# A change to a kernel

A Trainium2 kernel in raw Bass. Each change is traced through the code before it is run; then its result is given, and at the end why.

## The inputs

From the reference program:

~~~python
D_MODEL = 1024
BATCH = 1
SEQ = 1024
DEPTH = 2
DEC_BATCH = 8
DEC_SEQ = 1
PAST_LEN = 1024
PAGE_SIZE = 128
N_A = DEPTH // 2
N_B = DEPTH - N_A
M_HEADS = 4
M_DK = 128
M_DV = 256
M_CHUNK = 64
M_IN = 2 * M_HEADS * M_DK + 2 * M_HEADS * M_DV + 2 * M_HEADS
D_FF = 2816
CONV_W = 3
MLA_HEADS = 16
Q_LORA = 384
KV_LORA = 256
QK_NOPE = 64
QK_ROPE = 32
V_HEAD = 64
ROPE_THETA = 10000.0
Q_BLOCK = 128
ATT_SCALE = (QK_NOPE + QK_ROPE) ** -0.5
EPS = 1e-6
kernel_name = 'yoco_mlstm_mla_convffn_adaln_step'
~~~

The reference program's inputs, by name, type and shape:

~~~text
x_prompt: float32 [1, 1024, 1024]
x_sample: float32 [8, 1, 1024]
state_mlstm_C: float32 [1, 8, 4, 128, 256]
state_mlstm_n: float32 [1, 8, 4, 128]
state_mlstm_m: float32 [1, 8, 4]
state_conv: float32 [2, 8, 2, 2816]
cache_ckv: float32 [80, 128, 256]
cache_kpe: float32 [80, 128, 32]
page_table: int32 [8, 8]
c_prompt: float32 [1, 1024]
c_sample: float32 [8, 1024]
g_norm1: float32 [2, 1024]
g_norm2: float32 [2, 1024]
w_ada: float32 [2, 1024, 6144]
b_ada: float32 [2, 6144]
w_up: float32 [2, 1024, 5632]
w_conv: float32 [2, 3, 2816]
b_conv: float32 [2, 2816]
w_down: float32 [2, 2816, 1024]
w_m_in: float32 [1, 1024, 3080]
b_m_gates: float32 [1, 8]
g_m_head: float32 [1, 4, 256]
w_m_out: float32 [1, 1024, 1024]
g_kv_in: float32 [1024]
w_ada_kv: float32 [1024, 2048]
b_ada_kv: float32 [2048]
w_dkv: float32 [1024, 288]
g_kv: float32 [256]
w_uk: float32 [256, 16, 64]
w_uv: float32 [256, 16, 64]
w_dq: float32 [1, 1024, 384]
g_q: float32 [1, 384]
w_uq: float32 [1, 384, 1536]
w_o: float32 [1, 1024, 1024]
g_final: float32 [1024]
~~~

## The kernel

This version passes the check below. Parts that the changes do not touch are left out, as marked.

~~~python
from contextlib import ExitStack, contextmanager
import concourse.bass as bass
from concourse import mybir
F32 = mybir.dt.float32
F32R = mybir.dt.float32r
I32 = mybir.dt.int32
ALU = mybir.AluOpType
ACT = mybir.ActivationFunctionType
AX = mybir.AxisListType
P = 128
D = 1024
KT = D // P
SEQ = 1024
NS = 8
NT = SEQ + NS
# ... lines 16 to 18 left out
DV = 256
NCK = SEQ // P
NF = 2816 // P
EPS = 1e-6
MH = 16
KVL = 256
ATT_SCALE = float(64 + 32) ** -0.5
# ... lines 26 to 29 left out
G_HEAD, GPH = 4, 3
G_FF = G_HEAD + GPH * HEADS
U_GATES = 0
U_HEAD, UPH = 1, 8
# ... lines 34 to 42 left out
T_HEAD, TPH = 3, 22
# ... lines 44 to 100 left out
class Steps:
    def __init__(self, eng, sem):
        self.eng, self.sem, self.base, self.k, self.i, self.per = eng, sem, 0, 0, None, 0
    def done(self, ins):
        ins.then_inc(self.sem, 1)
        self.k += 1
    def sync(self):
        at = self.base + self.k
        self.eng.wait_ge(self.sem, at if self.i is None else self.i * self.per + at)
    def link(self, ins):
        self.done(ins)
        self.sync()
    @contextmanager
    def loop(self, start, end, per):
        self.base += self.k - start * per
        self.k, self.per = 0, per
        with self.eng.Fori(start, end) as i:
            self.i = i
            yield i
            assert self.k == per, (self.k, per)
        self.base += end * per
# ... lines 122 to 125 left out
def program(nc, t, ctx):
# ... lines 127 to 133 left out
    def flat(T, n, off=0):
        o = 1536 * (T % 2) + off
        return psf[:, o:o + n]
# ... lines 137 to 162 left out
    ident = R("ident", [P, P])
    ones = R("ones", [P, P])
# ... lines 165 to 172 left out
    nbuf_m = R("norm_buf_m", [P, 4160])
# ... lines 174 to 179 left out
    hs = R("h_tokens", [P, NCK, DV + 1])
    o_va = R.at
    va = R("v_aug", [P, NCK, DV + 1])
    o_bc = R.at
    bc = R("row_bcast", [P, 2, NT])
    cs = R("state_s", [P, NS, DV])
    caug = R("state_p", [P, DV + 1])
    ns_ = R("n_s", [P, NS])
    bs = R("emn_s", [P, NS])
# ... lines 189 to 191 left out
    kiw, prod = R("kiw", [P, NS]), R("prod", [P, NS])
    vs = R("v_rows", [NS, DV])
    sd, sh, sq2 = R("s_den", [P, 2, NS]), R("s_h", [P, 2, NS]), R("s_sq", [P, 2, NS])
    sv, hv, hd = R("s_var", [P, 2, NS]), R("h_var", [P, 3, NCK]), R("h_den", [P, 2, NCK])
# ... lines 196 to 199 left out
    rstd_m = Region(o_bc)("rstd_m", [P, NT])
    Q = Region(o_pair)
    g_, li, lf, m_ = (Q(n, [HEADS, NT]) for n in ("gate_g", "gate_li", "gate_lf", "gate_m"))
    Q = Region(o_hs)
    t3 = Q("gate_cols", [96, SEQ])
    rows = Q("gate_rows", [HEADS, 3, NT])
    Q = Region(o_bc + 4128)
    b_ = Q("gate_b", [HEADS, NT])
    Q = Region(o_bc + 8256)
    reset = Q("gate_reset", [HEADS, SEQ])
# ... lines 210 to 217 stand in the diff
             m=m_, b=b_, t3=t3, rows=rows, reset=reset, tmp=tmp,
             act_per=22, dve_per=PER["dve_m"])
    B0 = dict(hnh=hnh_m, hnl=hnl_m, acc=acc_m, rstd=rstd_m,
              sq=nbuf_m[:, 0:2048].rearrange("p (j n) -> p j n", j=2),
              xr=nbuf_m[:, 0:2048].rearrange("p (j n) -> p j n", j=2),
              hf=nbuf_m[:, 2048:4096].rearrange("p (j n) -> p j n", j=2))
    R = Region(LIMIT - 2 * 4 * KT * P)
    hi.append(R("w_hi2", [P, KT, P], F32R))
    lo.append(R("w_lo2", [P, KT, P], F32R))
    R = Region(o_va)
# ... lines 228 to 232 left out
    araw0 = Region(BASE)("ada_raw_start", [P, 4 * G_HEAD, KT, P])
    def ffn_buffers(n):
        R = Region(BASE)
        d = {}
        d["hnh"], d["hnl"] = R(f"hn_head_f{n}", [P, KT, NT], F32R), R(f"hn_rest_f{n}", [P, KT, NT], F32R)
# ... lines 238 to 275 left out
    BL = dict(hnh=hn_L[0], hnl=hn_L[1], acc=acc_l, rstd=rstd_l,
# ... lines 277 to 345 left out
    dve_step = sem("dve_step")
    full = sem("full")
# ... lines 348 to 364 left out
    samp_pe = sem("samp_pe")
    samp_dve = sem("samp_dve")
# ... lines 367 to 370 left out
    hs_ready = sem("hs_ready")
    hho_ready = sem("hho_ready")
    qw_ready = sem("qw_ready")
    dm_ready = sem("dm_ready")
    decay_ready = sem("decay_ready")
    cs_scaled = sem("cs_scaled")
    samp_var = sem("samp_var")
    samp_dev = sem("samp_dev")
# ... lines 379 to 422 left out
    a0_loaded = [sem(f"a0_loaded{g}") for g in range(G_HEAD)]
    free = [sem("free0"), sem("free1")]
    kv_loaded = [sem(f"kv_loaded{j}") for j in range(4)]
    A = Steps(nc.scalar, act_step)
    def fl(eng, T, i=0, tper=0):
        eng.wait_ge(full, T + 1 + i * tper)
    def ev(eng, T, i=0, tper=0):
        eng.wait_ge(free[T % 2], T // 2 + 1 + i * (tper // 2))
    def take(T, i=0, tper=0):
        if not (isinstance(i, int) and T // 2 + i * (tper // 2) == 0):
            nc.tensor.wait_ge(free[T % 2], T // 2 + i * (tper // 2))
    def load_unit(u, i=0, per=0, n=KT):
        if not (isinstance(i, int) and u + i * per < 2):
            nc.sync.wait_ge(w_split, u - 1 + i * per)
        at = u + i * per
        nc.sync.dma_start(raw[u % 2][:, 0:n, :], t["w_units"][bass.ds(at, 1), :, 0:n, :]
                          .rearrange("a p k c -> p (a k) c")).then_inc(w_loaded[u % 2], 16)
    def split_unit(u, i, per, free_fill, tper, n=KT):
        pool, s = nc.gpsimd, ring(u + per)
        pool.wait_ge(w_loaded[u % 2], (u // 2 + 1) * 16 + i * (per // 2 * 16))
        if free_fill is not None:
            fl(pool, free_fill, i, tper)
        pool.tensor_tensor(hi[s][:, 0:n, :], raw[u % 2][:, 0:n, :],
                           ones[:, :].unsqueeze(1).to_broadcast([P, n, P]), ALU.mult).then_inc(w_head, 1)
        pool.wait_ge(w_head, u + 1 + i * per)
        pool.tensor_tensor(lo[s][:, 0:n, :], raw[u % 2][:, 0:n, :], hi[s][:, 0:n, :].bitcast(F32),
                           ALU.subtract).then_inc(w_split, 1)
    def ring(u):
        if u < U_FF0:
            return [0, 1, 0, 1, 0, 0, 1, 0, 3][0 if u == U_GATES else 1 + (u - U_HEAD) % UPH]
        return (u - U_FF0) % 3
    def load_ada(u, i=0, per=0):
        if not (isinstance(i, int) and u + i * per < 4 * G_HEAD + 2):
            nc.sync.wait_ge(a_used, u - 1 + i * per)
        at = u + i * per
        nc.sync.dma_start(araw[u % 2][:, :, :], t["ada_units"][bass.ds(at, 1)]
                          .rearrange("a p k c -> p (a k) c")).then_inc(a_loaded[u % 2], 16)
    def pe_ada_units(g, parts, bank, i=0, per=0, before=None):
        pe = nc.tensor
        if 0 in parts and before is not None:
            pe.wait_ge(a_free, before + i * per)
        for a in parts:
            pe.wait_ge(a_loaded[a % 2], (2 * (g - G_HEAD) + a // 2 + 1) * 16 + i * (per * 32))
            pe_ada_unit(a, bank, araw[a % 2][:, :, :]).then_inc(a_used, 1)
    def pe_ada_unit(a, bank, w):
        for k in range(2):
            kt = 2 * a + k
            q = 32 * (kt % 4)
            mm = nc.tensor.matmul(ps[q:q + 32, bank, :], sc[:, kt * NC9:kt * NC9 + 32],
                                  w[:, 4 * k:4 * k + 4, :].rearrange("p q c -> p (q c)"),
                                  start=(kt < 4), stop=(kt >= 4))
# ... lines 474 to 481 left out
    def dve_ada_rows(g, bank, i=0, per=0):
        nc.vector.wait_ge(a_used, 4 * g + 4 + i * (per * 4))
        nc.vector.tensor_copy(ada_rows[g >= G_FF - 1][:, bank - 6, :], ps[:, bank, :]).then_inc(a_rows, 1)
    def pe_ada_turn(g, bank, i=0, per=0):
        pe = nc.tensor
        pe.wait_ge(a_rows, g + 1 + i * per)
# ... lines 488 to 491 left out
    def dve_ada(g, bank, i=0, per=0):
        dve = nc.vector
        dve.wait_ge(a_turned, g + 1 + i * per)
        at = 4 * g + i * (4 * per)
        dve.tensor_tensor(mod[:, bass.ds(at, 4), :],
                          ps[:, bank, 0:4 * NC9].rearrange("p (n c) -> p n c", c=NC9),
                          b_ada[:, bass.ds(at, 4)].unsqueeze(2).to_broadcast([P, 4, NC9]),
                          ALU.add).then_inc(a_free, 1)
    def products(out, wh, wl, xh, xl, cols, first, last):
        for p_, (w, v) in enumerate(((wh, xh), (wh, xl), (wl, xh))):
            for c, (a, b) in enumerate(cols):
                mm = nc.tensor.matmul(out(c), w, v[:, a:b], start=(first and p_ == 0),
# ... lines 504 to 510 stand in the diff
        for kt in range(KT):
            if wait_k is not None:
                pe.wait_ge(hn_ready, wait_k + kt)
            mm = products(lambda c: slot(T)[:, c, :], hi[s][:, kt, :], lo[s][:, kt, :],
# ... lines 515 to 520 stand in the diff
        pe.wait_ge(w_split, u + 2)
        for g in range(2):
            take(T + g)
        for kt in range(KT):
            pe.wait_ge(hn_ready, wait_k + max(kt, samples))
            for g in range(2):
                mm = products(lambda c: slot(T + g)[:, c, :], hi[s[g]][:, kt, :], lo[s[g]][:, kt, :],
                              xh[:, kt, :], xl[:, kt, :], THIRDS, kt == 0, kt == KT - 1)
                if kt == KT - 1:
                    mm.then_inc(full, 1)
    def pe_down(us, i, per, T, tper, tiles, tile_ready=None):
        nc.tensor.wait_ge(w_split, us[-1] + 1 + i * per)
        for m in range(KT):
            take(T + m, i, tper)
            for j, (u, (xh, xl)) in enumerate(zip(us, tiles)):
                if m == 0 and tile_ready is not None:
                    tile_ready(j)
                mm = products(lambda c: slot(T + m)[:, c, :], hi[ring(u + per)][:, m, :],
                              lo[ring(u + per)][:, m, :], xh, xl, THIRDS, j == 0, j == len(us) - 1)
            mm.then_inc(full, 1)
    def dve_add_down(T, i, tper, gate, tmp):
        dve = nc.vector
        for m in range(KT):
            fl(dve, T + m, i, tper)
# ... lines 545 to 552 left out
            dve.tensor_tensor(tmp[:, m, :], v[:, 2, SEQ - 2 * CH:CH], mod[:, gate + m, 1:NC9],
                              ALU.mult).then_inc(free[(T + m) % 2], 1)
        ev(dve, T + KT - 1, i, tper)
        dve.tensor_tensor(x[:, :, SEQ:NT], x[:, :, SEQ:NT], tmp[:, :, :], ALU.add)\
           .then_inc(x_done, 1)
    def act_squares(n, x_final, B):
        act = nc.scalar
        for k in range(KT):
            x_final(k)
            used = 6 * n + (0 if k < 2 else max(1, k - 2))
            if used:
                act.wait_ge(sq_used, used)
# ... lines 565 to 584 left out
    def pe_total(n, r, T, B):
        pe = nc.tensor
        pe.wait_ge(sq_used, 6 * n + 6)
        take(T)
        for a, b in SUMS[:2]:
            pe.matmul(flat(T, b - a, a), ones[:, :], B["acc"][:, a:b], start=True, stop=False)
        pe.wait_ge(sq_ready, 9 * n + 8)
        for a, b in SUMS[:2]:
            pe.matmul(flat(T, b - a, a), ones[:, :], B["sq"][:, 1, a:b], start=False, stop=True)
        pe.wait_ge(ss_ready, r + 1)
        pe.matmul(flat(T, NS, SEQ), ones[:, :], B["acc"][:, SEQ:NT], start=True, stop=True)\
          .then_inc(full, 1)
    def act_rstd(T, width, dst):
        act = nc.scalar
        A.link(act.activation(ln_now[:, :], ones[:, 0:1], ACT.Ln))
        fl(act, T)
        A.link(act.activation(dst, flat(T, NT), ACT.Ln, scale=1.0 / width, bias=eps[:, 0:1]))
        act.activation(dst, dst, ACT.Exp, scale=-0.5).then_inc(free[T % 2], 1)
    def dve_norm_out(n, T, gain, scale_tile, shift_tile, B, S, used=None, keep=False, between=None):
        dve = nc.vector
        hnh, hnl, xr, hf, rstd = B["hnh"], B["hnl"], B["xr"], B["hf"], B["rstd"]
        S.done(dve.scalar_tensor_tensor(amul[:, :, :], mod[:, scale_tile:scale_tile + KT, :], 1.0,
                                        gn[:, gain, :].unsqueeze(2).to_broadcast([P, KT, NC9]),
                                        ALU.add, ALU.mult))
        if not keep:
            ev(dve, T)
        for k in range(KT + 1):
# ... lines 612 to 616 left out
            if k == (1 if used is None else 4):
                S.link(dve.tensor_tensor(nsm[:, :, :], x[:, :, SEQ:NT],
                                         rstd[:, SEQ:NT].unsqueeze(1).to_broadcast([P, KT, NS]), ALU.mult))
# ... lines 620 to 622 left out
                if used is not None:
                    fl(dve, used)
                    between()
                S.link(dve.tensor_copy(hnh[:, :, SEQ:NT], nsm[:, :, :]))
                dve.tensor_tensor(hnl[:, :, SEQ:NT], nsm[:, :, :], hnh[:, :, SEQ:NT].bitcast(F32),
                                  ALU.subtract).then_inc(hn_ready, 1)
            if k:
                dve.wait_ge(hf_ready, 8 * n + k)
                dve.tensor_tensor(hnl[:, k - 1, 0:SEQ], hf[:, (k - 1) % 2, :],
                                  hnh[:, k - 1, 0:SEQ].bitcast(F32), ALU.subtract)\
                   .then_inc(hn_ready, 1)
    def act_norm_out(n, shift_tile, B, used=None):
        act = nc.scalar
        for k in range(KT):
            if used is not None and k < KT - 1:
                act.wait_ge(hn_used, k + 1)
            elif used is not None:
                fl(act, used)
            act.wait_ge(xr_ready, 8 * n + k + 1)
            if k >= 2:
                act.wait_ge(hn_ready, 9 * n + k - (used is not None and k <= 4))
# ... lines 644 to 647 left out
            act.activation(B["hnh"][:, k, 0:SEQ], B["hf"][:, k % 2, :], ACT.Copy).then_inc(hf_ready, 1)
# ... lines 649 to 651 left out
    def sp_ffn(U, ada, l, F):
        def adas(u, i=0):
            if ada is not None:
# ... lines 655 to 658 left out
        if ada is not None:
            adas(4 * ada)
        fl(nc.sync, (T_N1, T_N3)[l])
# ... lines 662 to 665 left out
        if ada is not None:
            adas(4 * (ada + 1))
        with nc.sync.Fori(1, 11) as i:
            for k in range(6):
                load_unit(U + 4 - 6 + k, i, 6)
                if ada is not None and k in (2, 5):
# ... lines 672 to 684 left out
    def pe_ffn(n, U, T, F, ada):
        pe = nc.tensor
        hnh, hnl, hh, hl = F["hnh"], F["hnl"], F["hh"], F["hl"]
# ... lines 688 to 694 left out
        if ada is not None:
            pe_ada_units(ada + 1, range(2, 4), 7)
        if ada is not None:
# ... lines 698 to 700 left out
        def down(i, per, tper, U2, T2):
            pe.wait_ge(h_ready, base + 2 * i)
            pe_down([U2, U2 + 1], i, per, T2, tper, [(hh[:, f, :], hl[:, f, :]) for f in range(2)])
        with pe.Fori(1, 11) as i:
            for g in range(2):
                pe_up(U + 4 + g - 6, i, 6, T + 4 + g - 12, 12, hnh, hnl)
            if ada is not None:
                pe_ada_units(ada + 2 - 1, range(2), 6, i, 1, ada + 2 - 1)
            down(i, 6, 12, U + 6 - 6, T + 6 - 12)
            if ada is not None:
                pe_ada_units(ada + 2 - 1, range(2, 4), 6, i, 1)
            for g in range(2):
                pe_up(U + 8 + g - 6, i, 6, T + 14 + g - 12, 12, hnh, hnl)
                if ada is not None and g == 0:
                    pe_ada_turn(ada + 2 - 1, 6, i, 1)
        down(11, 0, 0, U + 64, T + 4 + 120)
    def conv_tile(S_dve, F, f, i, T, tper, hbase):
# ... lines 718 to 721 left out
        ev(dve, T, i, tper)
# ... lines 723 to 736 left out
        fl(dve, T + 1, i, tper)
        dve.wait_ge(sil_ready, hbase + 2 * i + f + 1)
        dve.tensor_tensor(ht[:, f, :].rearrange("p (c n) -> p c n", n=CH),
                          si[:, :].rearrange("p (c n) -> p c n", n=CH), slot(T + 1),
                          ALU.mult).then_inc(free[(T + 1) % 2], 1)
# ... lines 742 to 745 left out
    def dve_ffn(S, n, layer, T, F, gate, ada):
# ... lines 747 to 750 left out
        def round_(i, tper, T2, first):
            S.done(dve.tensor_copy(F["cwl"][:, :, :], F["cw"][:, bass.ds(2 * i, 2), :]))
            S.link(dve.tensor_copy(F["cbl"][:, :, :, :], F["cb"][:, bass.ds(2 * i, 2), :, :]))
            conv_tile(S, F, 0, i, T2, tper, hbase)
            if ada is not None and first:
                dve_ada_rows(ada, 6)
            if not first:
                dve_add_down(T2 + 2, i, tper, gate, F["tmp"])
                if ada is not None:
                    dve_ada_rows(ada + 2 - 1, 6, i, 1)
            rest_of_h(F, 0, i, hbase)
            conv_tile(S, F, 1, i, T2 + (2 if first else 10), tper, hbase)
            if ada is not None and first:
# ... lines 764 to 766 left out
            elif ada is not None:
# ... lines 768 to 771 left out
        per = 2 + 14 + 1
        with S.loop(1, 11, per) as i:
# ... lines 774 to 776 left out
        dve.sem_inc(co_ready, 1)
    def act_ffn(n, layer, T, F):
        act = nc.scalar
        hbase = 22 * layer
        def tile(f, i, T2, tper, first):
            if not first:
                act.wait_ge(cv_ready, hbase + 2 * i + f - 1)
            elif layer:
# ... lines 785 to 787 left out
            fl(act, T2, i, tper)
            act.activation(F["aext"][:, f, 2:].rearrange("p (c n) -> p c n", n=CH), slot(T2), ACT.Copy)\
               .then_inc(free[T2 % 2], 1)
            act.wait_ge(cv_ready, hbase + 2 * i + f + 1)
            act.activation(F["sil"][:, :], F["cv"][:, :], ACT.Silu).then_inc(sil_ready, 1)
            ev(act, T2 + 1, i, tper)
            if not first:
                fl(act, T + 13 - 12, i, 12)
# ... lines 796 to 801 left out
    def head_fill(h):
        if isinstance(h, int) and h == 0:
            return lambda k: T_HEAD + k - (k < 3)
        return lambda k: T_HEAD + k
    def sp_mlstm(M):
        sp = nc.sync
        rows, bc, bs = M["rows"], M["bc"], M["bs"]
        for k in range(4):
            load_unit(U_HEAD + k)
            if k:
                for a in range(2):
                    load_ada(4 * G_HEAD + 2 * (k - 1) + a)
# ... lines 814 to 819 left out
        def head_loads(h):
            rs = t["row_scratch"][bass.ds(h, 1)]
            sp.dma_start(bc[:, :, :], rs[:, 0:2, :].to_broadcast([P, 2, NT])).then_inc(head_loaded, 16)
            sp.dma_start(bs[:, :], rs[:, 2, SEQ:NT].to_broadcast([P, NS])).then_inc(head_loaded, 16)
            sp.dma_start(M["cs"][:, :, :], t["state_C"][bass.ds(h, 1)].rearrange("h b d v -> d (h b) v"))\
# ... lines 825 to 827 left out
        def head_outs(h):
            sp.dma_start(t["C_prompt"][bass.ds(h, 1)].rearrange("h d v -> d (h v)"), M["caug"][:, 0:DV])\
              .then_inc(head_out, 16)
            sp.dma_start(t["n_prompt"][bass.ds(h, 1)].rearrange("h d v -> d (h v)"), M["caug"][:, DV:DV + 1])\
              .then_inc(head_out, 16)
            sp.dma_start(t["C_sample"][bass.ds(h, 1)].rearrange("h b d v -> d (h b) v"), M["cs"][:, :, :])\
# ... lines 834 to 836 left out
        def units(h, ks):
            for k in ks:
                load_unit(U_HEAD + k, h, UPH)
        def ada(h, ks):
            for k in ks:
                load_ada(4 * G_HEAD + k, h, 4 * GPH)
# ... lines 843 to 849 left out
        with sp.Fori(1, HEADS) as h:
            units(h, range(2))
            ada(h, range(2))
            sp.wait_ge(head_free, h)
            head_outs(h - 1)
            sp.wait_ge(head_out, 64 * h)
            head_loads(h)
            rest_of_head(h, range(2, 7))
            units(h, [7])
        sp.wait_ge(head_free, HEADS)
# ... lines 860 to 866 stand in the diff
                at = used0 if isinstance(h, int) and h + shift == 0 else used
                split_unit(U_HEAD + shift * UPH + k, h, UPH, at[k] + shift * TPH, TPH)
        split_unit(0, 0, 0, None, 0)
        split_unit(U_HEAD, 0, 0, None, 0)
        split_unit(U_HEAD + 1, 0, 0, T_GATES, 0)
        units(0, range(2, UPH))
        units(0, range(2), 1)
        with nc.gpsimd.Fori(1, HEADS - 1) as h:
            units(h, range(2, UPH))
            units(h, range(2), 1)
        units(HEADS - 1, range(2, UPH))
    def gate_rows(S, M):
# ... lines 879 to 881 left out
        fl(dve, T_GATES)
# ... lines 883 to 885 left out
        dve.tensor_copy(c3(g[:, :]), v[64:64 + HEADS]).then_inc(free[T_GATES % 2], 1)
        ev(dve, T_GATES)
# ... lines 888 to 891 left out
        dve.sem_inc(row_dve, 1)
# ... lines 893 to 904 left out
        S.done(dve.tensor_tensor(ck(rows[:, 1, 0:SEQ]), ck(rows[:, 0, 0:SEQ]),
                                 M["mp"][:, :].unsqueeze(2).to_broadcast([HEADS, NCK, P]), ALU.add))
        S.done(dve.tensor_tensor(rows[:, 0, SEQ:NT], li[:, SEQ:NT], m[:, SEQ:NT], ALU.subtract))
        S.done(dve.tensor_tensor(ck(g[:, 0:SEQ]), ck(t3[0:HEADS, :]),
                                 ck(rows[:, 0, 0:SEQ])[:, :, P - 1:P].to_broadcast([HEADS, NCK, P]),
                                 ALU.add))
        S.sync()
        dve.sem_inc(row_dve, 1)
        fl(dve, T_COLS)
        dve.tensor_copy(M["cols"][:, :, :, :].rearrange("p h q c -> p c q h"),
                        flat(T_COLS, SEQ).rearrange("p (c q z) -> p c q z", c=NCK, z=32)[:, :, 0:3, 0:HEADS])\
           .then_inc(free[T_COLS % 2], 1)
    def act_rows(M, second):
# ... lines 918 to 931 left out
        act.sem_inc(rows_ready, 1)
    def pe_mlstm(M):
        pe = nc.tensor
        hnh, hnl = M["hnh"], M["hnl"]
        pe_up_two(U_GATES, T_GATES, hnh, hnl, 2)
        qT, kT, vT, va, p_, wk, qw, ca, hs = (M[n] for n in ("qT", "kT", "vT", "va", "p", "wk", "qw", "caug", "hs"))
        ck = lambda a, c: a[:, c * P:(c + 1) * P]
        def cols():
            pe.wait_ge(rows_ready, 1)
            take(T_COLS)
            for c in range(NCK):
                mm = pe.transpose(flat(T_COLS, 96, c * P), M["t3"][:, c * P:(c + 1) * P], ident[0:96, 0:96])
            mm.then_inc(full, 1)
        def head(h):
            T = head_fill(h)
            for k in range(4):
                if k or not isinstance(h, int):
                    pe_up(U_HEAD + k, h, UPH, T(k), TPH, hnh, hnl)
                if isinstance(h, int) and k == 2:
                    cols()
                if k == 3:
                    pe_ada_turn(G_HEAD, 6, h, GPH)
                pe_ada_units(G_HEAD + k // 2, range(2 * (k % 2), 2 * (k % 2) + 2), 6 + k // 2, h, GPH,
                             G_HEAD if k == 0 else None)
            for k, src in ((4, kT[:, :]), (5, vT[:, 0, :]), (6, vT[:, 1, :])):
                ev(pe, T(k - 3), h, TPH)
# ... lines 958 to 999 stand in the diff
                pe.matmul(H, ck(p_, c), va[:, c, :], start=True, stop=False)
                pe.wait_ge(c_upd, 1 + c + 8 * h)
                pe.matmul(flat(T(9), DV + 1, 1024), wk[:, c, :], va[:, c, :], start=True, stop=True)\
# ... lines 1003 to 1016 stand in the diff
                    lambda j: pe.wait_ge(hho_ready, 1 + j + 2 * h))
            pe_ada_turn(G_HEAD + 2, 6, h, GPH)
        head(0)
        with pe.Fori(1, HEADS) as h:
            head(h)
    def act_mlstm(M):
        act = nc.scalar
        act_rows(M, False)
        def head(h):
            T = head_fill(h)
            c3 = lambda a: a.rearrange("p (c n) -> p c n", n=CH)
            def evac(k, dst, func=ACT.Copy, **kw):
                fl(act, T(k), h, TPH)
                act.activation(c3(dst), slot(T(k)), func, **kw).then_inc(free[T(k) % 2], 1)
            evac(0, M["qT"][:, :], scale=float(P) ** -0.5)
            if isinstance(h, int):
                act_rows(M, True)
            evac(1, M["kT"][:, :])
            evac(2, M["vT"][:, 0, :])
            evac(3, M["vT"][:, 1, :])
            act.wait_ge(dm_ready, 1 + h)
            act.activation(M["dm"][:, :, :], M["dm"][:, :, :], ACT.Exp).then_inc(decay_ready, 1)
            fl(act, T(4), h, TPH)
            for c in range(NCK):
                ins = act.activation(M["wk"][:, c, :], flat(T(4), P, c * P), ACT.Copy,
                                     scale=M["colh"][:, 1, c:c + 1])
                if c < NCK - 1:
                    A.done(ins)
                else:
                    ins.then_inc(free[T(4) % 2], 1)
            act.wait_ge(head_loaded, 64 + 64 * h)
            for b in range(NS):
                ins = act.activation(M["cs"][:, b, :], M["cs"][:, b, :], ACT.Copy,
                                     scale=M["bc"][:, 1, SEQ + b:SEQ + b + 1])
                if b < NS - 1:
# ... lines 1052 to 1060 stand in the diff
                    fl(act, T(9), h, TPH)
                A.link(act.activation(M["hs"][:, c, 0:DV], flat(T(9), DV, 512 * (c % 2)), ACT.Square,
                                      accum_out=M["hv"][:, 0, c:c + 1]))
                act.activation(M["hs"][:, c, :], flat(T(9), DV + 1, 512 * (c % 2)), ACT.Copy)\
                   .then_inc(h_free, 1)
            act.activation(M["hv"][:, 1, :], M["hv"][:, 0, :], ACT.Sqrt, scale=1.0 / DV)\
               .then_inc(hsq_ready, 1)
# ... lines 1068 to 1075 stand in the diff
        with A.loop(1, HEADS, M["act_per"]) as h:
            head(h)
    def dve_mlstm(S, M):
        dve = nc.vector
        gate_rows(S, M)
        ev(dve, T_COLS)
        def head(h):
            T = head_fill(h)
            bc, colh, caug, cs, ns = M["bc"], M["colh"], M["caug"], M["cs"], M["ns"]
            dve.wait_ge(head_loaded, 64 + 64 * h)
            S.link(dve.tensor_copy(colh[:, :, :], M["cols"][:, bass.ds(h, 1), :, :]))
            S.done(dve.memset(M["va"][:, :, DV:DV + 1], 1.0))
            dve.memset(caug[:, :], 0.0).then_inc(c_upd, 1)
            for c in range(NCK):
                ins = dve.scalar_tensor_tensor(M["dm"][:, c, :], bc[:, 0, c * P:(c + 1) * P],
                                               colh[:, 0, c:c + 1], M["cmask"][:, :], ALU.add, ALU.min)
                if c < NCK - 1:
                    S.done(ins)
                else:
                    ins.then_inc(dm_ready, 1)
            ev(dve, T(0), h, TPH)
            dve.tensor_tensor(M["qw"][:, :], M["qT"][:, 0:SEQ], bc[:, 1, 0:SEQ], ALU.mult)\
               .then_inc(qw_ready, 1)
            ev(dve, T(1), h, TPH)
            q_s, k_s = M["qT"][:, SEQ:NT], M["kT"][:, SEQ:NT]
            S.done(dve.tensor_tensor(M["kiw"][:, :], k_s, bc[:, 0, SEQ:NT], ALU.mult))
            S.link(dve.tensor_tensor(ns[:, :], ns[:, :], bc[:, 1, SEQ:NT], ALU.mult))
            S.link(dve.tensor_tensor(ns[:, :], ns[:, :], M["kiw"][:, :], ALU.add))
            S.done(dve.tensor_tensor(M["prod"][:, :], ns[:, :], q_s, ALU.mult))
            dve_ada_rows(G_HEAD, 6, h, GPH)
            dve_ada(G_HEAD, 6, h, GPH)
# ... lines 1107 to 1112 stand in the diff
            fl(dve, T(7), h, TPH)
# ... lines 1114 to 1150 stand in the diff
                if c < NCK - 1:
                    dve.wait_ge(h_full, c + 1 + 7 * h)
                else:
                    fl(dve, T(9), h, TPH)
                    dve.wait_ge(h_free, NCK + 8 * h)
                w = bc[:, 1, (c + 1) * P - 1:(c + 1) * P]
# ... lines 1157 to 1162 stand in the diff
            S.link(dve.reciprocal(hd[:, 1, :], hd[:, 0, :]))
            dve.wait_ge(hsq_ready, 1 + h)
            S.link(dve.tensor_tensor(hv[:, 1, :], hv[:, 1, :], hd[:, 1, :], ALU.mult))
            dve.tensor_tensor(hv[:, 1, :], hv[:, 1, :], hv[:, 1, :], ALU.mult).then_inc(hvar_ready, 1)
            dve.wait_ge(hdev_ready, 1 + h)
            S.link(dve.reciprocal(hd[:, 0, :], hv[:, 2, :]))
            S.link(dve.tensor_tensor(hd[:, 0, :], hd[:, 0, :], hd[:, 1, :], ALU.mult))
# ... lines 1170 to 1180 stand in the diff
                dve.scalar_tensor_tensor(of[:, j, 0:SEQ], flat(T2, SEQ), M["ghl"][:, j:j + 1],
                                         M["so"][:, j, 0:SEQ], ALU.mult, ALU.mult)\
                   .then_inc(free[T2 % 2], 1)
                ev(dve, T2, h, TPH)
                S.sync()
                dve.sem_inc(of_ready, 1)
                dve.wait_ge(oh_ready, j + 1 + 2 * h)
                dve.tensor_tensor(M["ol"][:, j, :], M["of"][:, j, :], M["oh"][:, j, :].bitcast(F32),
                                  ALU.subtract).then_inc(hho_ready, 1)
            dve_ada_rows(G_HEAD + 2, 6, h, GPH)
            dve.sem_inc(head_free, 1)
            dve.wait_ge(a_free, G_HEAD + 2 + h * GPH)
            dve_add_down(T(14), h, TPH, GT1, M["tmp"])
            dve_ada(G_HEAD + 2, 6, h, GPH)
# ... lines 1195 to 1202 left out
    HALF = [slice(0, 64), slice(64, P)]
# ... lines 1204 to 1206 left out
    def ring_take(step):
        F = AT[step]
# ... lines 1209 to 1224 left out
    def pool_split(name, after):
# ... lines 1226 to 1229 left out
        if after is not None:
            filled(pool, after)
        pool.tensor_tensor(h_, r_, ones[:, :].unsqueeze(1).to_broadcast([P, n, P]), ALU.mult).then_inc(w_head, 1)
# ... lines 1233 to 1236 left out
    def pool_attention(L, N):
        pool = nc.gpsimd
        fl(pool, T_DQ + 2)
# ... lines 1240 to 1244 left out
        def one(tile, r):
            n = r.stop - r.start
            v = ones[r, :].unsqueeze(1).to_broadcast([n, NCK, P])
# ... lines 1248 to 1303 left out
    def ident_row(r):
        return ones[r, :].unsqueeze(1).to_broadcast([r.stop - r.start, NCK, P])
# ... lines 1306 to 1313 left out
    def sp_mla():
# ... lines 1315 to 1317 left out
        for pos, name in enumerate(SPLIT_UNITS):
# ... lines 1319 to 1321 left out
            elif name[0] == "values":
# ... lines 1323 to 1328 left out
    def pe_latent(B, L):
        pe_up_two(U_DKV, T_DKV, B["hnh"], B["hnl"], 9 * 2 + 2)
        pe_up(U_DKV + 2, 0, 0, T_DKV + 2, 0, B["hnh"], B["hnl"], part_used=hn_used)
        pe_up_two(U_DQ, T_DQ, B["hnh"], B["hnl"], 9 * 3 + 2, 2)
        pe_up(U_DQ + 2, 0, 0, T_DQ + 2, 0, B["hnh"], B["hnl"])
        pe = nc.tensor
        for r, T, sums in ((3, T_CKN, L["ck_sum"]), (4, T_QN, L["cq_sum"])):
            pe.wait_ge(ss_ready, r + 1)
            take(T)
            for a, b in SUMS:
                mm = pe.matmul(flat(T, b - a, a), ones[:, :], sums[:, a:b], start=True, stop=True)
            mm.then_inc(full, 1)
    def latent_squares(S, T, raw_, tiles, sums, two):
# ... lines 1342 to 1350 left out
        dve.sem_inc(ss_ready, 1)
    def latent_split(S, T, raw_, tiles, gcol, rstd, xh, xl, first):
# ... lines 1353 to 1361 left out
        dve.sem_inc(lat_split, 1)
    def act_latent_raw(T, raw_, tiles):
        act = nc.scalar
        for k in range(tiles):
            fl(act, T + k)
            act.activation(raw_[:, k, :].rearrange("p (c n) -> p c n", n=CH), slot(T + k), ACT.Copy)\
               .then_inc(free[(T + k) % 2], 1)
    def act_latent_head(T, raw_, tiles, rstd, xh, first):
        act = nc.scalar
        act_rstd(T, tiles * P, rstd)
        for k in range(tiles):
            act.wait_ge(lat_ready, first + k + 1)
            act.activation(xh[:, k, :], raw_[:, k, :], ACT.Copy).then_inc(lat_head, 1)
    def dve_latent(S, B, L):
        dve = nc.vector
        T = T_DKV + 2
        cos, sin, ta, tb = L["cos"], L["sin"], L["ta0"], L["tb0"]
        c3 = lambda a: a.rearrange("p (c n) -> p c n", n=CH)
        def rope_products():
            S.done(dve.tensor_tensor(c3(ta[64:96, :]), slot(T)[64:96], c3(cos[64:96, :]), ALU.mult))
            dve.tensor_tensor(c3(tb[64:96, :]), slot(T)[96:128], c3(sin[96:128, :]), ALU.mult)\
               .then_inc(free[T % 2], 1)
# ... lines 1384 to 1394 left out
        dve.sem_inc(latent_out, 1)
        latent_split(S, T_QN, L["cqr"], 3, lambda k: gn[:, 5, 2 + k:3 + k], L["cq_sum"],
                     L["cqh"], L["cql"], 2)
    def pe_attention(L, N):
# ... lines 1399 to 1413 left out
        def projection(step, part, p):
            split_done(pe, ("heads", p))
            xh, xl = (ckh, ckl) if part == 2 else (cqh, cql)
# ... lines 1417 to 1465 left out
        def turn(h):
# ... lines 1467 to 1469 left out
            pe.transpose(ring_slot(step, P)[0:NCK], N["nm"][:, h % 2, :], ident[:, :]).then_inc(ring_full, 1)
# ... lines 1471 to 1545 left out
    def act_attention(L, N):
# ... lines 1547 to 1553 left out
        act.activation(N["id_r"][:, :], ident[:, :], ACT.Copy).then_inc(att_const, 1)
# ... lines 1555 to 1597 left out
    def dve_attention(S, L, N):
# ... lines 1599 to 1603 left out
        dve.sem_inc(k_rot_rest, 1)
        S.link(dve.tensor_copy(kl[1][ROT[1], :], kl[0][ROT[0], :].bitcast(F32)))
        dve.sem_inc(k_rot_rest, 1)
        def row_inverse(h):
# ... lines 1608 to 1611 left out
            dve.reciprocal(N["rinv"][:, :], ring_slot(step, 512)).then_inc(ring_free[AT[step] % 3], 1)
        def normalize(h):
# ... lines 1614 to 1618 left out
            for half in range(2):
                ins = dve.tensor_tensor(at[HALF[e], :, half, :],
                                        ps[HALF[half], 6 + e, :].rearrange("p (n q) -> p n q", q=P),
                                        N["rinv"][HALF[half], :].rearrange("p (n q) -> p n q", q=P), ALU.mult)
                if half:
                    ins.then_inc(o_free, 1)
# ... lines 1625 to 1642 left out
        def rests(p):
            for e in range(2):
                dve.wait_ge(q_head, 2 * p + e + 1)
                ins = dve.scalar_tensor_tensor(ql[e][HALF[e], :], ring_slot(("queries", p))[HALF[e]], ATT_SCALE,
                                               qh[e][HALF[e], :].bitcast(F32), ALU.mult, ALU.subtract)
                if e:
                    ins.then_inc(ring_free[AT["queries", p] % 3], 1)
                else:
                    S.done(ins)
            for e in range(2):
                dve.wait_ge(k_head, 2 * p + e + 1)
                ins = dve.tensor_tensor(kl[e][HALF[e], :], ring_slot(("keys", p))[HALF[e]],
                                        kh[e][HALF[e], :].bitcast(F32), ALU.subtract)
                if e:
                    ins.then_inc(ring_free[AT["keys", p] % 3], 1)
                else:
                    S.done(ins)
        def rope_samples(p):
# ... lines 1661 to 1668 left out
            dve.sem_inc(smp_dve, 1)
        def evict(step):
            F = AT.get(step)
# ... lines 1672 to 1741 left out
    def pe_two_sequences(hp, i, Z):
        pe = nc.tensor
        for j in range(2):
# ... lines 1745 to 1747 left out
            for a in range(2):
# ... lines 1749 to 1753 left out
                mm.then_inc(full, 1)
            for g in range(NCK):
                mm = pe.transpose(flat(T(2), P, g * P)[0:32], kp[:, g, :], ident[:, :])
            mm.then_inc(full, 1)
        for j in range(2):
# ... lines 1759 to 1769 left out
            mm.then_inc(full, 1)
# ... lines 1771 to 1794 left out
    def pe_samples(Z, L, N):
# ... lines 1796 to 1817 left out
        for m in range(KT):
            u = NMOD + m
            pe.wait_ge(a_loaded[u % 2], (u // 2 + 1 - 2 * G_HEAD) * 16)
# ... lines 1821 to 1824 left out
    def act_samples(Z):
        act = nc.scalar
        c = lambda T, a, i, dst, src: (fl(act, T, i, TS),
                                       act.activation(dst, src, ACT.Copy).then_inc(free[T % 2], 1))
        with act.Fori(0, NS // 4) as i:
            for hp in range(2):
# ... lines 1831 to 1835 left out
                for j in range(2):
                    T = T_SAMP + 8 * hp + 6 + j
                    act.wait_ge(z_nm, 1 + j + 2 * hp + 4 * i)
                    act.activation(Z["pr"][j][:, :], flat(T, SEQ + 1)[0:MH], ACT.Exp, bias=Z["nm"][:, j:j + 1],
                                   accum_out=Z["rs"][:, j:j + 1]).then_inc(free[T % 2], 1)
    def dve_samples(S, Z, L, N):
# ... lines 1842 to 1844 left out
        dve.sem_inc(z_dve, 1)
        dve.wait_ge(z_pe, 2)
        S.link(dve.tensor_copy(Z["ql"][:, :, :, :], ps[:, 6, 0:KVL].rearrange("p (a h b) -> p a b h", a=2, h=MH)))
        with S.loop(0, NS // 4, Z["dve_per"]) as i:
            for hp in range(2):
                for j in range(2):
# ... lines 1851 to 1856 left out
                    dve.sem_inc(z_qb, 1)
# ... lines 1858 to 1862 left out
                for j in range(2):
# ... lines 1864 to 1868 left out
                    dve.sem_inc(z_ptc, 1)
# ... lines 1870 to 1886 left out
        dve.sem_inc(z_dve, 1)
# ... lines 1888 to 1996 left out
    def _(dve):
        S = Steps(dve, dve_step)
        dve.memset(eps[:, :], EPS).then_inc(ones_ready, 1)
        dve.memset(ones[:, :], 1.0).then_inc(ones_ready, 1)
# ... lines 2001 to 2010 left out
        dve.wait_ge(a_free, G_HEAD)
# ... lines 2012 to 2037 left out
def kernel(**a):
# ... lines 2039 to 2076 left out
    for i in range(4):
        for pp in range(2):
            hs = slice(4 * i + 2 * pp, 4 * i + 2 * pp + 2)
# ... lines 2080 to 2149 left out
~~~

## The check

Each version is built for the chip and then run in the instruction-level simulator with its race detector on. The run must end, and the outputs must be finite and agree with the reference within bounds. A version can fail by a data race, a semaphore race, a deadlock, NaN or inf, wrong values, a read of memory that it has not written, or a refusal by the build. The simulator fills memory that was never written with NaN and refuses most reads of bytes that still belong to an earlier tile.

## Change 1, to the kernel above

~~~diff
--- before.py
+++ after.py
@@ -210,8 +210,8 @@
     nb = lambda t_, k, n=SEQ: t_[:, k * n:(k + 1) * n]
     M = dict(hnh=hnh_m, hnl=hnl_m, qT=nbuf_m[:, 0:NT], kT=nbuf_m[:, NT:2 * NT],
              vT=nbuf_m[:, 2 * NT:4 * NT].rearrange("p (j n) -> p j n", j=2),
-             so=nbuf_m[:, 0:2 * NT].rearrange("p (j n) -> p j n", j=2),
-             of=nbuf_m[:, 2 * NT:4 * NT].rearrange("p (j n) -> p j n", j=2),
+             of=nbuf_m[:, 0:2 * NT].rearrange("p (j n) -> p j n", j=2),
+             so=nbuf_m[:, 2 * NT:4 * NT].rearrange("p (j n) -> p j n", j=2),
              dm=dm, p=p_, wk=wk, qw=qw, oh=oh, ol=ol, hs=hs, va=va, bc=bc, cs=cs, caug=caug, ns=ns_,
              bs=bs, cols=cols, colh=colh, cmask=cmask, kiw=kiw, prod=prod, vs=vs, sd=sd, sh=sh,
              sq2=sq2, sv=sv, hv=hv, hd=hd, gh=gh, ghl=ghl, bg=bg, m0=m0, mp=mp, g=g_, li=li, lf=lf,
@@ -504,7 +504,7 @@
                                       stop=(last and p_ == 2))
         return mm
     THIRDS = [(c * CH, (c + 1) * CH) for c in range(3)]
-    def pe_up(u, i, per, T, tper, xh, xl, wait_k=None, part_used=None):
+    def pe_up(u, i, per, T, tper, xh, xl, wait_k=None, part_used=None, between=None):
         pe, s = nc.tensor, ring(u + per)
         pe.wait_ge(w_split, u + 1 + i * per)
         take(T, i, tper)
@@ -515,6 +515,8 @@
                           xh[:, kt, :], xl[:, kt, :], THIRDS, kt == 0, kt == KT - 1)
             if part_used is not None and kt < KT - 1:
                 mm.then_inc(part_used, 1)
+            if between is not None and kt < KT - 1:
+                between(kt)
         mm.then_inc(full, 1)
     def pe_up_two(u, T, xh, xl, wait_k, samples=0):
         pe, s = nc.tensor, (ring(u), ring(u + 1))
@@ -860,7 +862,7 @@
         head_outs(HEADS - 1)
         sp.wait_ge(head_out, 64 * HEADS)
     def pool_mlstm():
-        used = [T_HEAD + f for f in (12 - TPH, -1, 0, 1, 3, 2, 10, 9)]
+        used = [T_HEAD + f for f in (10 - TPH, -1, 0, 1, 3, 2, 8, 9)]
         used0 = [None, T_GATES, head_fill(0)(0), head_fill(0)(1), head_fill(0)(3), head_fill(0)(2)] + used[6:]
         def units(h, ks, shift=0):
             for k in ks:
@@ -958,42 +960,22 @@
                 take(T(k), h, TPH)
                 for c in range(NCK):
                     mm = pe.transpose(flat(T(k), P, c * P), ck(src, c), ident[:, :])
+                if k == 6:
+                    for j in range(2):
+                        mm = pe.transpose(flat(T(6), P, 1024 + j * P)[0:NS], vT[:, j, SEQ:NT], ident[:, :])
                 mm.then_inc(full, 1)
             ev(pe, T(0), h, TPH)
             take(T(7), h, TPH)
             for c in range(NCK):
                 mm = pe.matmul(flat(T(7), P, c * P), ck(kT, c), ck(qT, c), start=True, stop=True)
             mm.then_inc(full, 1)
-            take(T(8), h, TPH)
-            for j in range(2):
-                mm = pe.transpose(flat(T(8), P, 1024 + j * P)[0:NS], vT[:, j, SEQ:NT], ident[:, :])
-            mm.then_inc(samp_pe, 1)
             pe_ada_turn(G_HEAD + 1, 7, h, GPH)
-            for g in range(2):
-                pe.wait_ge(samp_dve, 1 + g + 5 * h)
-                for b in range(4):
-                    bb = 4 * g + b
-                    mm = pe.matmul(flat(T(8), DV, b * DV), ident[0:NS, bb:bb + 1].to_broadcast([NS, P]),
-                                   M["vs"][:, :], start=True, stop=True)
-                mm.then_inc(samp_pe, 1)
-            pe.wait_ge(samp_dve, 4 + 5 * h)
-            pe.matmul(flat(T(8), NS, 1024), ones[:, :], M["prod"][:, :], start=True, stop=True)
-            for j in range(2):
-                for b in range(NS):
-                    o = 1024 + NS + j * NS + b
-                    mm = pe.matmul(flat(T(8), 1, o), M["cs"][:, b, j * P:(j + 1) * P],
-                                   qT[:, SEQ + b:SEQ + b + 1], start=True, stop=True)
-            mm.then_inc(samp_pe, 1)
-            pe.wait_ge(samp_dve, 5 + 5 * h)
-            for j in range(2):
-                mm = pe.matmul(flat(T(8), NS, 1024 + 64), ones[:, :], M["sq2"][:, j, :],
-                               start=(j == 0), stop=(j == 1))
-            mm.then_inc(full, 1)
-            for k in (4, 5, 6, 7):
-                ev(pe, T(k), h, TPH)
-            pe.wait_ge(qw_ready, 1 + h)
-            take(T(9), h, TPH)
-            for c in range(NCK):
+            def chunk(c):
+                if c == 0:
+                    for k in (4, 5, 6, 7):
+                        ev(pe, T(k), h, TPH)
+                    pe.wait_ge(qw_ready, 1 + h)
+                    take(T(9), h, TPH)
                 if c >= 2:
                     pe.wait_ge(h_free, c - 1 + 8 * h)
                 H = flat(T(9), DV + 1, 512 * (c % 2))
@@ -1003,14 +985,48 @@
                   .then_inc(c_full, 1)
                 mm = pe.matmul(H, ck(qw, c), ca[:, :], start=False, stop=True)
                 mm.then_inc(full if c == NCK - 1 else h_full, 1)
+            def sample_rows(g):
+                pe.wait_ge(samp_dve, 1 + g + 5 * h)
+                for b in range(4):
+                    bb = 4 * g + b
+                    mm = pe.matmul(flat(T(11), DV, b * DV), ident[0:NS, bb:bb + 1].to_broadcast([NS, P]),
+                                   M["vs"][:, :], start=True, stop=True)
+                mm.then_inc(samp_pe, 1)
+            def sample_products():
+                pe.wait_ge(samp_dve, 4 + 5 * h)
+                pe.matmul(flat(T(11), NS, 1024), ones[:, :], M["prod"][:, :], start=True, stop=True)
+                for j in range(2):
+                    for b in range(NS):
+                        o = 1024 + NS + j * NS + b
+                        mm = pe.matmul(flat(T(11), 1, o), M["cs"][:, b, j * P:(j + 1) * P],
+                                       qT[:, SEQ + b:SEQ + b + 1], start=True, stop=True)
+                mm.then_inc(samp_pe, 1)
+            def beside_o0(kt):
+                if kt:
+                    chunk(kt - 1)
+            def beside_o1(kt):
+                if kt in (0, 2):
+                    if kt == 0:
+                        take(T(11), h, TPH)
+                    sample_rows(kt // 2)
+                elif kt == 4:
+                    sample_products()
+            pe_up(U_HEAD + 4, h, UPH, T(8), TPH, hnh, hnl, between=beside_o0)
+            pe_ada_units(G_HEAD + 2, range(2), 6, h, GPH, G_HEAD + 1)
+            chunk(NCK - 2)
+            chunk(NCK - 1)
+            pe_up(U_HEAD + 5, h, UPH, T(10), TPH, hnh, hnl, between=beside_o1)
+            pe_ada_units(G_HEAD + 2, range(2, 4), 6, h, GPH)
+            pe.wait_ge(samp_dve, 5 + 5 * h)
             for j in range(2):
-                pe_up(U_HEAD + 4 + j, h, UPH, T(10 + 2 * j), TPH, hnh, hnl)
-                pe_ada_units(G_HEAD + 2, range(2 * j, 2 * j + 2), 6, h, GPH, G_HEAD + 1 if j == 0 else None)
-                take(T(11 + 2 * j), h, TPH)
-                if j == 0:
-                    pe.wait_ge(hs_ready, 1 + h)
+                mm = pe.matmul(flat(T(11), NS, 1024 + 64), ones[:, :], M["sq2"][:, j, :],
+                               start=(j == 0), stop=(j == 1))
+            mm.then_inc(full, 1)
+            pe.wait_ge(hs_ready, 1 + h)
+            for j in range(2):
+                take(T(12 + j), h, TPH)
                 for c in range(NCK):
-                    mm = pe.transpose(flat(T(11 + 2 * j), P, c * P), hs[:, c, j * P:(j + 1) * P], ident[:, :])
+                    mm = pe.transpose(flat(T(12 + j), P, c * P), hs[:, c, j * P:(j + 1) * P], ident[:, :])
                 mm.then_inc(full, 1)
             pe_down([U_HEAD + 6, U_HEAD + 7], h, UPH, T(14), TPH,
                     [(M["oh"][:, j, :], M["ol"][:, j, :]) for j in range(2)],
@@ -1052,9 +1068,9 @@
                     A.done(ins)
                 else:
                     ins.then_inc(cs_scaled, 1)
-            act.wait_ge(samp_var, 1 + h)
-            act.activation(M["sv"][:, 1, :], M["sv"][:, 0, :], ACT.Sqrt).then_inc(samp_dev, 1)
             for c in range(NCK):
+                if c == NCK - 2:
+                    evac(8, M["so"][:, 0, :], ACT.Sigmoid)
                 if c < NCK - 1:
                     act.wait_ge(h_full, c + 1 + 7 * h)
                 else:
@@ -1068,8 +1084,10 @@
             act.wait_ge(hvar_ready, 1 + h)
             act.activation(M["hv"][:, 2, :], M["hv"][:, 1, :], ACT.Sqrt, bias=eps[:, 0:1])\
                .then_inc(hdev_ready, 1)
+            evac(10, M["so"][:, 1, :], ACT.Sigmoid)
+            act.wait_ge(samp_var, 1 + h)
+            act.activation(M["sv"][:, 1, :], M["sv"][:, 0, :], ACT.Sqrt).then_inc(samp_dev, 1)
             for j in range(2):
-                evac(10 + 2 * j, M["so"][:, j, :], ACT.Sigmoid)
                 act.wait_ge(of_ready, j + 1 + 2 * h)
                 act.activation(M["oh"][:, j, :], M["of"][:, j, :], ACT.Copy).then_inc(oh_ready, 1)
         head(0)
@@ -1107,6 +1125,8 @@
             dve_ada_rows(G_HEAD + 1, 7, h, GPH)
             for j in range(2):
                 fl(dve, T(5 + j), h, TPH)
+                if j:
+                    dve.tensor_copy(M["vs"][:, :], flat(T(6), DV, 1024)[0:NS]).then_inc(samp_dve, 1)
                 dve.tensor_copy(M["va"][:, :, j * P:(j + 1) * P],
                                 flat(T(5 + j), SEQ).rearrange("p (c n) -> p c n", n=P))\
                    .then_inc(free[T(5 + j) % 2], 1)
@@ -1114,37 +1134,7 @@
             dve.wait_ge(decay_ready, 1 + h)
             dve.tensor_tensor(M["p"][:, :], flat(T(7), SEQ), M["dm"][:, :, :].rearrange("p c n -> p (c n)"),
                               ALU.mult).then_inc(free[T(7) % 2], 1)
-            dve.wait_ge(samp_pe, 1 + 4 * h)
-            dve.tensor_copy(M["vs"][:, :], flat(T(8), DV, 1024)[0:NS]).then_inc(samp_dve, 1)
             dve_ada(G_HEAD + 1, 7, h, GPH)
-            dve.wait_ge(cs_scaled, 1 + h)
-            for g in range(2):
-                dve.wait_ge(samp_pe, 2 + g + 4 * h)
-                for b in range(4):
-                    bb = 4 * g + b
-                    ins = dve.scalar_tensor_tensor(cs[:, bb, :], flat(T(8), DV, b * DV),
-                                                   M["kiw"][:, bb:bb + 1], cs[:, bb, :], ALU.mult, ALU.add)
-                    if b < 3:
-                        S.done(ins)
-                    else:
-                        ins.then_inc(samp_dve, 1)
-            S.sync()
-            dve.sem_inc(samp_dve, 1)
-            dve.wait_ge(samp_pe, 4 + 4 * h)
-            sd, sh = M["sd"], M["sh"]
-            S.link(dve.tensor_copy(sd[:, 1, :], flat(T(8), NS, 1024)))
-            S.link(dve.scalar_tensor_tensor(sd[:, 0, :], sd[:, 1, :], -1.0, sd[:, 1, :], ALU.mult, ALU.max))
-            S.link(dve.tensor_tensor(sd[:, 0, :], sd[:, 0, :], M["bs"][:, :], ALU.max))
-            S.link(dve.reciprocal(sd[:, 1, :], sd[:, 0, :]))
-            S.link(dve.tensor_tensor(sh[:, :, :], flat(T(8), 2 * NS, 1024 + NS)
-                                     .rearrange("p (j b) -> p j b", b=NS),
-                                     sd[:, 1:2, :].to_broadcast([P, 2, NS]), ALU.mult))
-            dve.tensor_tensor(M["sq2"][:, :, :], sh[:, :, :], sh[:, :, :], ALU.mult).then_inc(samp_dve, 1)
-            fl(dve, T(8), h, TPH)
-            dve.tensor_scalar(M["sv"][:, 0, :], flat(T(8), NS, 1024 + 64), 1.0 / DV, EPS, ALU.mult, ALU.add)\
-               .then_inc(samp_var, 1)
-            dve.wait_ge(samp_dev, 1 + h)
-            dve.reciprocal(sd[:, 1, :], M["sv"][:, 1, :]).then_inc(free[T(8) % 2], 1)
             for c in range(NCK):
                 dve.wait_ge(c_full, c + 1 + 8 * h)
                 dve.wait_ge(c_upd, c + 1 + 8 * h)
@@ -1157,6 +1147,19 @@
                 dve.scalar_tensor_tensor(caug[:, :], caug[:, :], w, flat(T(9), DV + 1, 1024),
                                          ALU.mult, ALU.add)\
                    .then_inc(c_upd if c < NCK - 1 else free[T(9) % 2], 1)
+            dve.wait_ge(cs_scaled, 1 + h)
+            for g in range(2):
+                dve.wait_ge(samp_pe, 1 + g + 3 * h)
+                for b in range(4):
+                    bb = 4 * g + b
+                    ins = dve.scalar_tensor_tensor(cs[:, bb, :], flat(T(11), DV, b * DV),
+                                                   M["kiw"][:, bb:bb + 1], cs[:, bb, :], ALU.mult, ALU.add)
+                    if b < 3:
+                        S.done(ins)
+                    else:
+                        ins.then_inc(samp_dve, 1)
+            S.sync()
+            dve.sem_inc(samp_dve, 1)
             hs, hd, hv = M["hs"], M["hd"], M["hv"]
             S.link(dve.scalar_tensor_tensor(hd[:, 0, :], hs[:, :, DV], -1.0, hs[:, :, DV], ALU.mult, ALU.max))
             S.link(dve.tensor_tensor(hd[:, 0, :], hd[:, 0, :], colh[:, 2, :], ALU.max))
@@ -1170,11 +1173,27 @@
             dve.tensor_tensor(hs[:, :, 0:DV], hs[:, :, 0:DV],
                               hd[:, 0, :].unsqueeze(2).to_broadcast([P, NCK, DV]), ALU.mult)\
                .then_inc(hs_ready, 1)
+            dve.wait_ge(samp_pe, 3 + 3 * h)
+            sd, sh = M["sd"], M["sh"]
+            S.link(dve.tensor_copy(sd[:, 1, :], flat(T(11), NS, 1024)))
+            S.link(dve.scalar_tensor_tensor(sd[:, 0, :], sd[:, 1, :], -1.0, sd[:, 1, :], ALU.mult, ALU.max))
+            S.link(dve.tensor_tensor(sd[:, 0, :], sd[:, 0, :], M["bs"][:, :], ALU.max))
+            S.link(dve.reciprocal(sd[:, 1, :], sd[:, 0, :]))
+            S.link(dve.tensor_tensor(sh[:, :, :], flat(T(11), 2 * NS, 1024 + NS)
+                                     .rearrange("p (j b) -> p j b", b=NS),
+                                     sd[:, 1:2, :].to_broadcast([P, 2, NS]), ALU.mult))
+            dve.tensor_tensor(M["sq2"][:, :, :], sh[:, :, :], sh[:, :, :], ALU.mult).then_inc(samp_dve, 1)
+            fl(dve, T(11), h, TPH)
+            dve.tensor_scalar(M["sv"][:, 0, :], flat(T(11), NS, 1024 + 64), 1.0 / DV, EPS, ALU.mult, ALU.add)\
+               .then_inc(samp_var, 1)
+            dve.wait_ge(samp_dev, 1 + h)
+            dve.reciprocal(sd[:, 1, :], M["sv"][:, 1, :]).then_inc(free[T(11) % 2], 1)
+            ev(dve, T(11), h, TPH)
             S.link(dve.tensor_tensor(sh[:, :, :], sh[:, :, :], sd[:, 1:2, :].to_broadcast([P, 2, NS]), ALU.mult))
             S.link(dve.tensor_copy(M["ghl"][:, :], M["gh"][:, bass.ds(h, 1), :]))
             for j in range(2):
-                of, T2 = M["of"], T(11 + 2 * j)
-                ev(dve, T(10 + 2 * j), h, TPH)
+                of, T2 = M["of"], T(12 + j)
+                ev(dve, T(8 + 2 * j), h, TPH)
                 S.done(dve.scalar_tensor_tensor(of[:, j, SEQ:NT], sh[:, j, :], M["ghl"][:, j:j + 1],
                                                 M["so"][:, j, SEQ:NT], ALU.mult, ALU.mult))
                 fl(dve, T2, h, TPH)
~~~

### Trace

1. Hunks in order.
 - `of` moves to `nbuf_m[:, 0:2*NT]` (over qT and kT), and `so` to `2*NT:4*NT` (over vT).
 - `pe_up` gains `between`, called for kt 0..6.
 - Pool `used`: entry 0 goes from 12 to 10, entry 6 from 10 to 8.
 - PE: the v-row transposes join T(6); the old T(8) block goes; `chunk`, `sample_rows` and `sample_products` run inside two `pe_up` calls. Fills are now T(8)=o0, T(9)=chunks, T(10)=o1, T(11)=samples, T(12) and T(13)=hs transposes.
 - ACT: `evac(8)` before chunk 6; `evac(10)` and the sample Sqrt after `hdev_ready`.
 - DVE: the `vs` copy sits before the second `va` copy; cs updates follow the chunk loop; sample statistics follow `hs_ready`; `ev(dve, T(11))` is new; `of` reads T(12+j).

2. Fill numbers and banks. `T_HEAD=3`, so T(6)=9, T(7)=10, T(8)=11, T(9)=12, T(10)=13, T(11)=14, T(12)=15, T(13)=16, plus 22h. Odd fills use banks 3-5, even fills 0-2. Head 0 shifts only k<3. Increments of `full` come in the order o0 end (T8), chunk 7 (T9), o1 end (T10), the sq2 matmul (T11), then T12 and T13. That is one each, in fill order, so every `fl` threshold holds.

3. Frees. T(8) is freed by ACT `evac(8)`, T(9) by DVE's last caug update, T(10) by `evac(10)`, T(11) by DVE's reciprocal, T(12) and T(13) by the `of` products. Takes at h=0: T(8) needs free[1]>=5 (T(6) freed); T(9) free[0]>=6; T(10) free[1]>=6; T(11) free[0]>=7; T(12) free[1]>=7; T(13) free[0]>=8. Each is the preceding fill of that parity. At h=1 every number gains 11. No fill lacks a free and none has two.

4. Can an open accumulation be spoiled? The o0 sum stays open in banks 3-5 over its kt steps while `chunk` writes banks 0-2 with `start=True`. The o1 sum (T(10), banks 3-5) is open while samples write 0-2. The Trainium skill's PSUM page says a first matmul clears bits only in its own bank, in the quadrants written. The groups share no bank, so nothing is cleared. `mm` inside `chunk` is local, so `pe_up`'s final `mm.then_inc(full, 1)` is still its own matmul.

5. Chunk count. `beside_o0` at kt 0 does nothing; kt 1..6 give chunks 0..5; chunks 6 and 7 are explicit. Chunk 5 waits `h_free` 4+8h, which ACT reaches at c=3. ACT blocks at c=6 in `evac(8)` for full of T(8); PE's path to that full needs only h_free 4. Chunk 6 needs 5 and chunk 7 needs 6, both reached before ACT's c=6. `c_upd` 1+c: the memset gives 1 and DVE's c-th update gives c+2, so chunk 7's 8 is met. No cycle.

6. Can chunk 0 be starved inside `pe_up`? It waits for frees of T(4..7) and `qw_ready`. DVE frees T(5) and T(6) after `dve_ada_rows(G_HEAD + 1, 7)`, whose units PE used at k=2,3; T(7) needs `decay_ready`, given by ACT before its T(4) work. `pe_ada_turn(G_HEAD + 1, 7)` precedes o0 and depends on those rows only. All come without chunk 0.

7. v rows. Both vT halves are written before T(6): the k=5 step waits evac 2, the k=6 step waits evac 3. The new transposes land at offset 1024, bank 5, apart from columns 0..1023. DVE copies `vs` after `fl(T(6))`; the free is on the later `va` copy. Could the o0 matmuls overwrite bank 5 under the `vs` read? VectorE is a strict FIFO on the PSUM page, and the skill's DRAIN account says the next op starts only after the pipe empties, so the later copy's completion covers the earlier read. The previous head's PE reads of `vs` ended before DVE's wait for its second `samp_pe`.

8. Sample semaphores. `samp_pe`: two rows plus products, 3 per head; DVE waits 1+g+3h and 3+3h, which match. `samp_dve`: vs (1), g=0 (2), g=1 (3), `sem_inc` (4), sq2 (5); PE waits 1, 2, 4, 5 (+5h). Value 4 needs all four increments, so the sequencer's `sem_inc` cannot stand in for a late cs update. Rows of g=1 rewrite banks 0-1 only after DVE's g=0 update.

9. Does `beside_o1` deadlock? At kt=0 it takes T(11): T(9) freed by DVE after chunk 7, which PE has already issued, and after `h_free` 8. DVE then waits `cs_scaled` (ACT, before its chunks) and `samp_pe`. At kt=2 and kt=4 PE waits on those DVE steps. DVE goes on through hsq, hvar and hdev, all before ACT's `evac(10)`. Then hs_ready, `samp_pe` 3, sq2; PE emits T(11) full; DVE signals `samp_var`; ACT, past `evac(10)`, gives `samp_dev`; DVE frees T(11). Chain complete.

10. Overlays. Is vT dead when `so[:,0]` is written? `evac(8)` waits T(8) full, after PE's T(5) and T(6) transposes, the only printed vT readers. `so[:,1]` comes later still.
 Is qT dead when DVE writes `of[:,0]`? PE reads its sample columns in `sample_products`; DVE has waited `samp_pe` 3+3h, and T(7) scores and DVE's own qw/prod reads are earlier. kT likewise.
 Next head: ACT's evac 0 and 1 overwrite `of`. DVE's last read, `ol = of - oh`, raises `hho_ready`, which PE awaits for both j before T(14) finishes, hence before the next T(0) and T(1) full. `so` reads by DVE precede that as well, covering evac 2 and 3.

11. Pool slots. Units k=0..7 use slots 1,0,1,0,0,1,0,3. k6 reuses k4's slot, last read in T(8): 8 is right. Next k0 reuses k5's slot, T(10): 10 is right. k7 waits T(9); the lines placing slot 3 are left out, but an overlay of `va` (Region(o_va)) would be covered, since chunk 7 is va's last reader. PE still uses o0, ada 0-1, o1, ada 2-3 in the old relative order, so loader waits printed keep their order; `rest_of_head` is left out.

12. Counts and visibility. ACT steps: 7 wk + 7 cs + 8 squares = 22, equal to `act_per`. DVE's counted steps are only moved (6 cs dones, 5 statistic links), so `PER["dve_m"]` is undisturbed. `reciprocal` into sd increments free, and `ev(dve, T(11))` makes it visible before `sh` uses it. `so` is awaited by `ev(dve, T(8 + 2*j))`, matching both evacs. caug's last update is known complete through take(T(11)), `samp_pe`, DVE, before `head_free`.

13. Bank conflicts. ACT reads chunk bank c%2 while PE writes the other or awaits `h_free`; bank 2 is guarded by c_full/c_upd. The sq2 matmuls in bank 2 start after DVE's `sh` read signalled `samp_dve` 5. Bank 6 for G_HEAD+2 keeps its `a_free` wait.

14. Weighing. No fault is found. The riskiest new access is DVE writing `of` over qT/kT, closed by `dve.wait_ge(samp_pe, 3 + 3 * h)` before it and by the `hho_ready` wait before the next head's evacuation. The forecast is a pass, the residue being the left-out loader lines.

Verdict before the run: it passes the check (chance of passing: 88 in 100).

### Result

The version passed the check. It also gave the right result on a Trainium2 chip.

## Why change 1 passed

A near version failed with a data race:

~~~text
RaceCondition: Single-core race (core 0)
READ(s_den_93) without proper synchronization with prior op WRITE(s_den_93) which is DVE instruction #113, but this READ is only synchronized with DVE instructions through #112.
Prior Instruction I-12687 : DVE Reciprocal wait:S[samp_dev]>=1 out=[dt.float32@s_den_93_set+8:[[16, 128], [1, 8]]] in=[dt.float32@s_var_96_set+8:[[16, 128], [1, 8]]]  update:S[free0]++1
Current Instruction I-12688 : DVE TensorTensor out=[dt.float32@s_h_94_set:[[16, 128], [1, 16]]] in=[dt.float32@s_h_94_set:[[16, 128], [1, 16]], dt.float32@s_den_93_set+8:[[16, 128], [0, 2], [1, 8]]] op=AluOpType.mult  update:S[dve_step]++1
~~~

From that version to this one (the hunks that bear on the fault; 6 others are left out):

~~~diff
--- before.py
+++ after.py
@@ -1191,4 +1189,5 @@
             dve.wait_ge(samp_dev, 1 + h)
             dve.reciprocal(sd[:, 1, :], M["sv"][:, 1, :]).then_inc(free[T(11) % 2], 1)
+            ev(dve, T(11), h, TPH)
             S.link(dve.tensor_tensor(sh[:, :, :], sh[:, :, :], sd[:, 1:2, :].to_broadcast([P, 2, NS]), ALU.mult))
             S.link(dve.tensor_copy(M["ghl"][:, :], M["gh"][:, bass.ds(h, 1), :]))
~~~

The tightest place is `sd[:, 1, :]`. DVE writes it with `reciprocal`, whose only increment goes to `free[T(11) % 2]`, and the next `tensor_tensor` on `sh` reads it. At h=0, T(11) is fill 14, so `ev(dve, T(11), h, TPH)` waits for `free0` to reach 14 // 2 + 1 = 8, and the eighth increment there is the reciprocal's own.

The near version lacks that `ev`. Its message names the pair exactly: I-12687, the Reciprocal updating `free0`, and I-12688, the TensorTensor reading `s_den`, synchronized with DVE only through #112 while the writer is #113.

The rule is the Trainium skill's: the DRAIN does not make a same-engine read-after-write safe, so a semaphore wait or an explicit drain is needed.

The kernel before the change had both instructions too. There the chunk loop stood between them: later `wait_ge(c_upd, ...)` waits on DVE's own caug updates and the `hd` `S.link` calls waited for DVE work after the reciprocal. Moving the statistics behind `hs_ready` removed that cover, and the `ev` restores it. The six other hunks between the near version and this one are not printed; the message names only this pair of instructions.

The trace in hindsight. Step 12 decided it: it names the reciprocal, its `free` increment and the new `ev`. Step 14 ranked `of` over qT/kT riskier, though the near run broke at `sd`.

Step 7 is false in "the next op starts only after the pipe empties": the skill page says a next op that is not held starts earlier. What the printed lines give is that the `vs` copy stands before the `va` copy in DVE's FIFO.

Step 1 is false in saying `chunk` runs "inside two `pe_up` calls": chunks 0 to 5 run inside the first, and 6 and 7 between the two, as step 5 says.

Step 11 rested partly on left-out lines, the place of slot 3 and `rest_of_head`; the pass settles that they are compatible in this run.

To carry over. When a block is moved later on VectorE, check each result whose only increment is a buffer-free semaphore: the intervening waits that made it visible to the next VectorE reader may have stayed behind.
